# A change to a kernel

A Trainium2 kernel in Tile. Each change is traced through the code before it is run; then its result is given, and at the end why.

## The inputs

From the reference program:

~~~python
D_MODEL = 2048
BATCH = 1
SEQ = 1024
DEPTH = 1
D_MIX = D_MODEL
D_GMLP = D_MIX // 2
D_LRU = D_MIX - D_GMLP
CHUNK = 128
GMLP_HEAD_DIM = 128
N_GMLP_HEADS = D_GMLP // GMLP_HEAD_DIM
LRU_BLOCK = 128
N_LRU_BLOCKS = D_LRU // LRU_BLOCK
CONV_WIDTH = 4
LRU_C = 8.0
D_PLE = 256
EPS = 1e-6
D_IN_PROJ = 3 * D_GMLP + 2 * D_LRU
kernel_name = "hymba_gmlp_rglru_sandwich_ple"
_first_inputs = setup_inputs
_narrow_inputs = setup_inputs
~~~

The reference program's inputs, by name, type and shape:

~~~text
x: float32 [1, 1024, 2048]
p: float32 [1, 1, 1024, 256]
pre_g: float32 [1, 2048]
w_in: float32 [1, 2048, 5120]
gmlp_ln_g: float32 [1, 1024]
gmlp_ln_b: float32 [1, 1024]
gmlp_ws: float32 [1, 8, 128, 128]
gmlp_bs: float32 [1, 8, 128]
conv_w: float32 [1, 4, 1, 1024]
conv_b: float32 [1, 1024]
w_a: float32 [1, 8, 128, 128]
b_a: float32 [1, 8, 128]
w_x: float32 [1, 8, 128, 128]
b_x: float32 [1, 8, 128]
lam: float32 [1, 1024]
gmlp_out_g: float32 [1, 1024]
lru_out_g: float32 [1, 1024]
w_out: float32 [1, 2048, 2048]
post_g: float32 [1, 2048]
w_pe: float32 [1, 256, 2048]
w_pg: float32 [1, 2048, 2048]
~~~

## The kernel

This version passes the check below. Lines that stand in the diff are not repeated here, as marked.

~~~python
from contextlib import ExitStack
import concourse.bass as bass
import concourse.tile as tile
from concourse import mybir
from concourse.masks import make_identity
from concourse._compat import with_exitstack
F32 = mybir.dt.float32
F32R = mybir.dt.float32r
AF = mybir.ActivationFunctionType
ALU = mybir.AluOpType
P = 128
T = 1024
D = 2048
TH = 512
NH = 8
NC = 4
EPS = 1e-6
N_RAW = 5
N_HL = 3
N_ACT = 32
N_LD = 4
N_H = 10
_COLS = [("pre_g", 16), ("ln_g", 8), ("ln_b", 8), ("conv_w", 32), ("conv_b", 8), ("b_a", 8),
         ("b_x", 8), ("lam", 8), ("gmlp_out_g", 8), ("lru_out_g", 8), ("post_g", 16)]
_OFF = {}
_n = 0
for _name, _w in _COLS:
# ... lines 28 to 41 stand in the diff
    pool = ctx.enter_context(tc.tile_pool(name="work", bufs=1))
    zp = ctx.enter_context(tc.tile_pool(name="zp", bufs=8, space=bass.MemoryType.PSUM))
    dpool = ctx.enter_context(tc.tile_pool(name="spill", bufs=1, space=bass.MemoryType.DRAM))
    HALF = [slice(0, TH), slice(TH, T)]
    load, store = nc.sync, nc.scalar
    def dram(name, *shape):
        return dpool.tile(list(shape), F32, name=name)
    def quarters(name):
        return [[dram(f"{name}{q}_{c}", P, 2, TH) for c in range(NC)] for q in range(4)]
    xn_d, y_d, yn_d, o_d, h_d = (quarters(n) for n in ("xn", "y", "yn", "o", "h"))
    m_d = [[dram(f"m{h}_{j}", P, TH) for j in range(2)] for h in range(NH)]
    pe_d = [dram(f"pe{u}", P, 4, TH) for u in range(NH)]
    def parts(name, n, names):
        return [{k: dram(f"{name}{u}_{k}", P, TH) for k in names} for u in range(n)]
    cv = cpool.tile([P, NCOL], F32, name="cv")
    ones_r = cpool.tile([P, P], F32R, name="ones_r")
    ones = ones_r.bitcast(F32)
    ident = cpool.tile([P, P], F32, name="ident")
    def col(name, i):
        o = _OFF[name] + i
        return cv[:, o:o + 1]
    def t_raw():
        return pool.tile([P, T], F32, tag="raw", bufs=N_RAW, name="w_raw")
    def t_act(name, dtype=F32, shape=(P, 2, TH)):
        return pool.tile(list(shape), dtype, tag="act", bufs=N_ACT, name=name)
    def t_ld(name, shape=(P, 2, TH), dtype=F32):
        return pool.tile(list(shape), dtype, tag="ld", bufs=N_LD, name=name)
    def t_h(name):
        return pool.tile([P, TH], F32, tag="h", bufs=N_H, name=name)
    def t_halo(name):
        return pool.tile([P, TH + 3], F32, tag="h", bufs=N_H, name=name)
    def psum(name="z"):
        return zp.tile([P, TH], F32, tag="z", name=name)
    def sub(out, a, b, engine=None):
        (engine or nc.vector).tensor_tensor(out=out, in0=a, in1=b, op=ALU.subtract)
    def add(out, a, b, engine=None):
        (engine or nc.vector).tensor_tensor(out=out, in0=a, in1=b, op=ALU.add)
    def mul(out, a, b, engine=None):
        (engine or nc.vector).tensor_tensor(out=out, in0=a, in1=b, op=ALU.mult)
    def copy(out, src):
        nc.scalar.activation(out=out, in_=src, func=AF.Copy)
    def split(hi, lo, src):
        copy(hi, src)
        sub(lo, src, hi.bitcast(F32))
    def rsqrt_small(dst, src, n):
        s = cpool.tile([P, n], F32, tag=f"rs_s{n}", bufs=2, name="rs_s")
        nc.scalar.activation(out=s, in_=src, func=AF.Sqrt)
        nc.vector.reciprocal(out=dst, in_=s)
        mul(s, dst, dst)
        mul(s, s, src)
        nc.vector.tensor_scalar(out=s, in0=s, scalar1=-0.5, scalar2=1.5, op0=ALU.mult, op1=ALU.add)
        mul(dst, dst, s)
    def rms_small(accs, n, dst):
        m = dst.shape[1]
        ps = psum("g")
        for j in range(m):
            for i, acc in enumerate(accs):
                nc.tensor.matmul(ps[:, j:j + 1], lhsT=acc[:, j * P:(j + 1) * P], rhs=ones[:, 0:1],
                                 start=i == 0, stop=i == len(accs) - 1)
        v = cpool.tile([P, m], F32, tag=f"rms_v{m}", bufs=2, name="rms_v")
        nc.vector.tensor_scalar(out=v, in0=ps[:, 0:m], scalar1=1.0 / n, scalar2=EPS,
                                op0=ALU.mult, op1=ALU.add)
        rsqrt_small(dst, v, m)
    def spread(src, dst):
# ... lines 106 to 117 stand in the diff
        if first:
            nc.scalar.activation(out=acc, in_=src, func=AF.Square)
        else:
            tmp = t_h("sq") if tmp is None else tmp
            nc.scalar.activation(out=tmp, in_=src, func=AF.Square)
            add(acc, acc, tmp, nc.gpsimd)
    def norm_half(accs, n, name, j):
        small = cpool.tile([P, 4], F32, tag="small", bufs=4, name="small")
        rms_small(accs, n, small)
# ... lines 127 to 132 stand in the diff
        def put(self, v, c, src):
            a = t_act("a" + v + "h", F32R), t_act("a" + v + "l", F32R)
            split(a[0], a[1], src)
            self.made[v, c] = a
        def quarter(self, v, c):
            if (v, c) not in self.made:
                self.put(v, c, self.fetch({"11": 0, "12": 1, "21": 2, "22": 3}[v], c))
        def t12(self, c):
            if ("T1", c) in self.made:
                return
            x11, x12 = self.fetch(0, c), self.fetch(1, c)
            sub(x12, x12, x11)
            x22 = self.fetch(3, c)
# ... lines 146 to 166 stand in the diff
        def __init__(self, w, n, acts, turned=False):
            self.w, self.n, self.acts, self.turned = w, n, acts, turned
        def raw(self, q, j):
            t = t_raw()
            load.dma_start(out=t, in_=self.w[j, q])
            return t
        def hl(self, raw):
            hl = pool.tile([P, 2, T], F32R, tag="hl", bufs=N_HL, name="w_hl")
            split(hl[:, 0], hl[:, 1], raw)
            return hl
        def run(self, pss, v, hl, j, fresh=True):
            m = 8 // self.n
            for i in range(m):
                kp = j * m + i
                a = [x[:, kp % 2] for x in self.acts.made[v, kp // 2]]
                for n, (w, x) in enumerate(((0, 0), (1, 0), (0, 1))):
                    for u, ps in enumerate(pss):
                        if self.turned:
                            l, r = a[x][:, u * P:(u + 1) * P], hl[:, w, i * TH:(i + 1) * TH]
# ... lines 186 to 193 stand in the diff
            m = 8 // self.n
            return range(j * m // 2, (j * m + m + 1) // 2)
        def set1(self, p1, p2, u2, u4):
            tiles = range(self.n)
            pa = [psum() for _ in tiles]
            a11 = []
            for j in tiles:
                for c in self.chunks(j):
                    self.acts.quarter("11", c)
                a11.append(self.raw(0, j))
                self.run(pa, "11", self.hl(a11[-1]), j)
            self.each(p1, pa)
            pb = [psum() for _ in tiles]
            for j in tiles:
                for c in self.chunks(j):
# ... lines 209 to 239 stand in the diff
                    add(a12, a12, a11)
                    self.run(pa, "T3", self.hl(a11), j)
                    self.run(pb, "22", self.hl(a12), j)
# ... lines 243 to 257 stand in the diff
                self.run(pa, "T3", self.hl(a11), j)
# ... lines 259 to 272 stand in the diff
                self.run(pb, "22", self.hl(a12), j)
            self.each(p3, pb)
    def groups(w, sizes, acts):
        at = 0
        for n in sizes:
            yield at, Group(w[at:at + n], n, acts)
            at += n
    class First1:
        def __init__(self, d, at, done, turned=False):
            self.d, self.at, self.done, self.t = d, at, done, {}
        def p1(self, u, ps):
            self.t[u, 1] = t_h("c11")
            copy(self.t[u, 1], ps)
        def p2(self, u, ps):
            t = self.t[u, 1]
            add(t, t, ps)
            self.done(self.at + u, t)
        def u2(self, u, ps):
            self.t[u, 2] = t_h("u2")
            copy(self.t[u, 2], ps)
            store.dma_start(out=self.d[self.at + u]["u2"], in_=self.t[u, 2])
        def u4(self, u, ps, b):
            t = t_h("u4")
            if b is None:
                copy(t, ps)
            else:
                add(t, self.t[u, 2], b)
            store.dma_start(out=self.d[self.at + u]["u4"], in_=t)
        def run(self, group):
            group.set1(self.p1, self.p2, self.u2, self.u4)
    store.dma_start(out=cv, in_=cols)
    make_identity(nc, ident)
    nc.vector.tensor_scalar(out=ones_r, in0=ident, scalar1=0.0, scalar2=1.0, op0=ALU.mult, op1=ALU.add)
    cs = cpool.tile([P, 8], F32, name="cs")
    ncs = cpool.tile([P, 8], F32, name="ncs")
    def softplus8():
        lam = cv[:, _OFF["lam"]:_OFF["lam"] + 8]
        y, z, z2, q = (cpool.tile([P, 8], F32, name=f"lam_{n}") for n in ("y", "z", "z2", "q"))
        nc.scalar.activation(out=y, in_=lam, func=AF.Abs)
        nc.scalar.activation(out=y, in_=y, func=AF.Exp, scale=-1.0)
        nc.vector.tensor_scalar(out=z, in0=y, scalar1=2.0, scalar2=None, op0=ALU.add)
        nc.vector.reciprocal(out=z, in_=z)
        mul(z, z, y)
        mul(z2, z, z)
        nc.vector.memset(q, 1.0 / 19.0)
        for d in (17, 15, 13, 11, 9, 7, 5, 3, 1):
            mul(q, q, z2)
            nc.vector.tensor_scalar(out=q, in0=q, scalar1=1.0 / d, scalar2=None, op0=ALU.add)
        mul(q, q, z)
        nc.vector.tensor_scalar(out=z2, in0=lam, scalar1=-1.0, scalar2=0.0, op0=ALU.mult, op1=ALU.max)
        nc.vector.scalar_tensor_tensor(out=q, in0=q, scalar=2.0, in1=z2, op0=ALU.mult, op1=ALU.add)
        nc.vector.tensor_scalar(out=cs, in0=q, scalar1=8.0, scalar2=None, op0=ALU.mult)
        nc.vector.tensor_scalar(out=ncs, in0=q, scalar1=-8.0, scalar2=None, op0=ALU.mult)
    pa = []
    we_raw = [t_raw()]
    pr = []
    for k in range(2):
        pr.append(t_act("pr"))
        load.dma_start(out=pr[k], in_=pT[k].rearrange("p (j t) -> p j t", j=2))
        if k == 0:
            load.dma_start(out=we_raw[0], in_=w_e[0])
    for k in range(2):
        pa.append((t_act("pah", F32R), t_act("pal", F32R)))
        split(pa[k][0], pa[k][1], pr[k])
    xr = {}
    accx = [t_act("accx") for _ in range(2)]
    def load_x(q, c):
        xr[q, c] = t_act("xr")
        load.dma_start(out=xr[q, c], in_=xq[q, c])
    def square_x(q, c):
        j = q % 2
        if (q, c) in ((0, 0), (1, 0)):
            nc.scalar.activation(out=accx[j], in_=xr[q, c], func=AF.Square)
        else:
            tmp = t_ld("xsq")
            nc.scalar.activation(out=tmp, in_=xr[q, c], func=AF.Square)
            add(accx[j], accx[j], tmp, nc.gpsimd if j else nc.vector)
    order = [(q, c) for c in range(NC) for q in range(4)]
    rb = []
    def norm_x():
        for j in range(2):
            rb.append(norm_half([accx[j][:, 0], accx[j][:, 1]], D, "rb", j))
    def normed_x(q, c):
        for e in range(2):
            nc.vector.scalar_tensor_tensor(out=xr[q, c][:, e], in0=xr[q, c][:, e],
                                           scalar=col("pre_g", 8 * (q // 2) + 2 * c + e),
                                           in1=rb[q % 2], op0=ALU.mult, op1=ALU.mult)
        store.dma_start(out=xn_d[q][c], in_=xr[q, c])
    for n in range(4):
        if n:
            we_raw.append(t_raw())
            load.dma_start(out=we_raw[n], in_=w_e[n])
        for qc in order[6 * n:6 * n + 6]:
            load_x(*qc)
        hl = pool.tile([P, 2, T], F32R, tag="hl", bufs=N_HL, name="w_hl")
        split(hl[:, 0], hl[:, 1], we_raw[n])
        for qc in order[6 * n:6 * n + 6]:
            square_x(*qc)
        if n == 3:
            norm_x()
        for b in range(4 * n, 4 * n + 4):
            pss = [psum(), psum()]
            for k in range(2):
                o = ((b - 4 * n) * 2 + k) * P
                for i, (w, x) in enumerate(((0, 0), (1, 0), (0, 1))):
                    for j, ps in enumerate(pss):
                        nc.tensor.matmul(ps, lhsT=hl[:, w, o:o + P], rhs=pa[k][x][:, j],
                                         start=k == 0 and i == 0, stop=k == 1 and i == 2)
            for j, ps in enumerate(pss):
                t = t_h("pe")
                copy(t, ps)
                store.dma_start(out=pe_d[b % 8][:, 2 * (b // 8) + j], in_=t)
    softplus8()
    def fetch_x(q, c):
        t = t_ld("xn")
# ... lines 388 to 410 stand in the diff
    class LastV:
        def __init__(self):
            self.u = {}
        def tile_of(self, tb):
            if tb not in gv:
                gv[tb] = t_act("gv")
            return gv[tb]
        def gelu(self, tb, r):
            dst = self.tile_of(tb)[:, r]
            nc.scalar.activation(out=dst, in_=dst, func=AF.Gelu_apprx_tanh)
            nc.vector.bn_stats(out=st[:, tb, r], in_=dst)
# ... lines 422 to 429 stand in the diff
            add(self.tile_of(u + 4)[:, 1], self.u[u, "u4"], ps)
            self.gelu(u + 4, 1)
        def p74(self, u, ps):
            add(self.tile_of(u)[:, 1], self.u[u, "u2"], ps)
            self.gelu(u, 1)
        def p3(self, u, ps):
            add(self.tile_of(u + 4)[:, 0], self.u[u, "u4"], ps)
            self.gelu(u + 4, 0)
# ... lines 438 to 449 stand in the diff
        for h in range(4 * n, 4 * n + 4):
            o = (h - 4 * n) * P
            nc.vector.scalar_tensor_tensor(out=mb[:, h], in0=ps[:, o:o + P], scalar=col("ln_b", h),
                                           in1=mb[:, h], op0=ALU.mult, op1=ALU.add)
    mv = cpool.tile([P, 8, 2], F32, name="mv")
    var = cpool.tile([P, 8], F32, name="var")
    rv = cpool.tile([P, 8], F32, name="rv")
    for tb in range(8):
        nc.vector.bn_aggr(out=mv[:, tb], in_=st[:, tb].rearrange("p a b -> p (a b)"))
    nc.vector.tensor_scalar(out=var, in0=mv[:, :, 1], scalar1=EPS, scalar2=None, op0=ALU.add)
    rsqrt_small(rv, var, 8)
# ... lines 461 to 479 stand in the diff
        cw = [col("conv_w", 4 * b + j) for j in range(4)]
        nc.vector.tensor_scalar(out=xc, in0=xb[:, 3:], scalar1=cw[3], scalar2=col("conv_b", b),
                                op0=ALU.mult, op1=ALU.add)
        for j in (2, 1, 0):
# ... lines 484 to 509 stand in the diff
            b = self.b
            if j == 0:
                nc.vector.tensor_copy(out=self.xb[1][:, 0:3], in_=self.xb[0][:, TH:TH + 3])
            xc = conv(b, self.xb[j])
# ... lines 514 to 519 stand in the diff
                ps = psum("g")
                for m, (w, x) in enumerate(((wh, xch), (wh, xcl), (wl, xch))):
                    nc.tensor.matmul(ps, lhsT=w, rhs=x, start=m == 0, stop=m == 2)
                nc.scalar.activation(out=dst, in_=ps, func=AF.Sigmoid, bias=col(bias, b))
            th, q = t_h("th"), t_h("q")
            nc.scalar.activation(out=th, in_=r, func=AF.Tanh, scale=cs[:, b:b + 1])
            mul(i, i, xc)
            nc.scalar.activation(out=q, in_=g, func=AF.Sigmoid)
            mul(g, g, q)
            nc.scalar.activation(out=r, in_=r, func=AF.Exp, scale=ncs[:, b:b + 1])
            nc.scalar.activation(out=q, in_=r, func=AF.Square)
            nc.vector.scalar_tensor_tensor(out=th, in0=q, scalar=1.0, in1=th, op0=ALU.add, op1=ALU.mult)
            nc.scalar.activation(out=th, in_=th, func=AF.Sqrt)
            if j == 0:
                nc.vector.memset(th[:, 0:1], 1.0)
            mul(i, i, th)
            nc.vector.tensor_tensor_scan(out=q, data0=r, data1=i,
                                         initial=0.0 if j == 0 else self.carry,
                                         op0=ALU.mult, op1=ALU.add)
            if j == 0:
                self.carry = cpool.tile([P, 1], F32, tag="carry", bufs=2, name="carry")
                nc.vector.tensor_copy(out=self.carry, in_=q[:, TH - 1:TH])
# ... lines 542 to 550 stand in the diff
        def put(self, k):
            def f(u, ps):
# ... lines 553 to 574 stand in the diff
            mul(g, g, u)
            mul(m, m, g)
            store.dma_start(out=y_d[2 + j][h // 2][:, h % 2], in_=m)
            add_sq(acc[:, HALF[j]], m, h == 0, u)
        def p1(self, u, ps):
            self.u0 = t_h("u0")
            copy(self.u0, ps)
# ... lines 582 to 601 stand in the diff
        t = t_ld("y")
        if (q, c) in normed:
            load.dma_start(out=t, in_=yn_d[q][c])
            return t
# ... lines 606 to 613 stand in the diff
                                           scalar=col("gmlp_out_g" if i else "lru_out_g", 2 * c + e),
                                           in1=s, op0=ALU.mult, op1=ALU.mult)
        store.dma_start(out=yn_d[q][c], in_=t)
        return t
    acca = acc
    acc = cpool.tile([P, T], F32, tag="acco", name="acco")
    o_u = parts("ou", NH, ("u2", "u4"))
    started = set()
    def done_o(u, q, t, last=None):
        store.dma_start(out=o_d[q][u // 2][:, u % 2], in_=t)
        j = q % 2
        if last is not None:
            sq = t_h("sq")
            nc.scalar.activation(out=sq, in_=t, func=AF.Square)
            last.setdefault(j, []).append(sq)
# ... lines 629 to 634 stand in the diff
    class Last2:
# ... lines 636 to 651 stand in the diff
            t = self.t[u, "u4"]
            add(t, t, ps)
            self.done(self.at + u, 1, t)
        def run(self, group):
            group.set2(self.p7, self.p74, self.p3)
# ... lines 657 to 663 stand in the diff
    def fetch_h(q, c):
        t = t_ld("h")
        if (q, c) in normed_h:
            load.dma_start(out=t, in_=h_d[q][c])
            return t
        normed_h.add((q, c))
        i, j = q // 2, q % 2
# ... lines 671 to 678 stand in the diff
                                           in1=s_o[j], op0=ALU.mult, op1=ALU.mult)
        add(t, t, x, nc.gpsimd)
        store.dma_start(out=h_d[q][c], in_=t)
        return t
    acco = acc
# ... lines 684 to 695 stand in the diff
    ah2 = Acts(fetch_h)
    for at, g in groups(w_g2, C2, ah2):
        Last2(z_u, at, g.n, done_z).run(g)
def kernel(**inputs):
    import numpy as np
    import concourse.bacc as bacc
    from concourse.bass_utils import run_bass_kernel_spmd
    f = {k: np.asarray(v) for k, v in inputs.items()}
    def units(n1, n2, k1, k2, sizes):
        tiles = []
        at = 0
        for n in sizes:
            m = 8 // n
            for j in range(n):
                kq = []
                for w in (n1, n2):
                    for k in (k1, k2):
                        a = w[k + j * m * P:k + (j + 1) * m * P, at * P:(at + n) * P]
                        kq.append(a.reshape(m, P, n * P).transpose(1, 0, 2).reshape(P, T))
                tiles.append(np.stack(kq))
            at += n
        return np.stack(tiles)
    w_in = f["w_in"][0]
    w_out = f["w_out"][0]
    w_pg = f["w_pg"][0]
    u, v, ga, xb, gb = (w_in[:, 1024 * i:1024 * (i + 1)] for i in range(5))
    wv = []
    for j in range(4):
        wv.append(np.stack([v[k + 256 * j:k + 256 * (j + 1), n:n + 512].reshape(2, P, 512)
                            .transpose(1, 0, 2).reshape(P, T) for n in (0, 512) for k in (0, 1024)]))
    o_n = (w_out[:, :1024], w_out[:, 1024:], 1024, 0)
    g_n = (w_pg[:, :1024], w_pg[:, 1024:], 0, 1024)
    cols = {
        "pre_g": f["pre_g"][0].reshape(16, P).T,
        "ln_g": f["gmlp_ln_g"][0].reshape(8, P).T,
        "ln_b": f["gmlp_ln_b"][0].reshape(8, P).T,
        "conv_w": f["conv_w"][0].reshape(4, 8, P).transpose(2, 1, 0).reshape(P, 32),
        "conv_b": f["conv_b"][0].reshape(8, P).T,
        "b_a": f["b_a"][0].T,
        "b_x": f["b_x"][0].T,
        "lam": f["lam"][0].reshape(8, P).T,
        "gmlp_out_g": f["gmlp_out_g"][0].reshape(8, P).T,
        "lru_out_g": f["lru_out_g"][0].reshape(8, P).T,
        "post_g": f["post_g"][0].reshape(16, P).T,
    }
    arrays = {
# ... lines 742 to 749 stand in the diff
        "w_g2": units(*g_n, C2),
        "w_e": f["w_pe"][0].reshape(2, P, 4, 4, P).transpose(2, 1, 3, 0, 4).reshape(4, P, T),
        "wsT": f["gmlp_ws"][0].transpose(2, 0, 1),
        "w_ax": np.concatenate([f["w_a"][0], f["w_x"][0]], axis=2),
        "cols": np.concatenate([cols[n] for n, _ in _COLS], axis=1),
        "bs": f["gmlp_bs"][0].reshape(1, NH * P),
    }
    arrays = {k: np.ascontiguousarray(v) for k, v in arrays.items()}
    nc = bacc.Bacc("TRN2", target_bir_lowering=False, num_devices=1, dynamic_dma_scratch_size=1024)
    args = [nc.dram_tensor(k, v.shape, mybir.dt.from_np(v.dtype), kind="ExternalInput").ap()
            for k, v in arrays.items()]
    args.append(nc.dram_tensor("outq", (4, NH, P, TH), F32, kind="ExternalOutput").ap())
    with tile.TileContext(nc) as tc:
        block_kernel(tc, *args)
    r = run_bass_kernel_spmd(nc, [arrays], core_ids=[0])
    out = r.results[0]["outq"].reshape(2, 2, NH, P, TH)
    return np.ascontiguousarray(out.transpose(1, 4, 0, 2, 3).reshape(T, D)).reshape(1, T, D)
~~~

## The check

Each version is built for the chip and then run in the instruction-level simulator with its race detector on. The run must end, and the outputs must be finite and agree with the reference within bounds. A version can fail by a data race, a semaphore race, a deadlock, NaN or inf, wrong values, a read of memory that it has not written, or a refusal by the build. The simulator fills memory that was never written with NaN and refuses most reads of bytes that still belong to an earlier tile. Tile gives a tile its slot at its first write; tiles of one tag take their slots in the order in which the code first writes them, while other ready work may be reordered; a deadlock over slots is found when the kernel is built.

## Change 1, to the kernel above

~~~diff
--- before.py
+++ after.py
@@ -28,14 +28,15 @@
     _OFF[_name] = _n
     _n += _w
 NCOL = _n
-A_V = (4,)
+L1 = (1, 1, 1, 1, 4)
 ONES8 = (1,) * 8
-B1 = (4, 1, 1, 1, 1)
-B2 = (1,) * 6 + (2,)
-C1 = (4, 1, 1, 1, 1)
-C2 = (1,) * 8
+U1 = (2, 1, 1, 1, 1, 2)
+B1 = (4, 4)
+B2 = (2, 1, 1, 1, 1, 2)
+C1 = (4, 4)
+C2 = (2, 1, 1, 1, 1, 1, 1)
 @with_exitstack
-def block_kernel(ctx: ExitStack, tc: tile.TileContext, xq, pT, w_v, w_l, w_u, w_o1, w_o2, w_g1,
+def block_kernel(ctx: ExitStack, tc: tile.TileContext, xq, pT, w_v, w_l1, w_l2, w_u1, w_u2, w_o1, w_o2, w_g1,
                  w_g2, w_e, wsT, w_ax, cols, bs, outq):
     nc = tc.nc
     cpool = ctx.enter_context(tc.tile_pool(name="const", bufs=1))
@@ -106,12 +107,12 @@
         hi = cpool.tile([P, 4], F32R, tag="sp_hi", bufs=2, name="sp_hi")
         lo = cpool.tile([P, 4], F32R, tag="sp_lo", bufs=2, name="sp_lo")
         split(hi, lo, src)
-        dg = t_ld("diag", (P, 2, 4, P), F32R)
         ps = psum("g")
         for i, r in enumerate((hi, lo)):
-            nc.vector.tensor_tensor(out=dg[:, i], in0=ident.unsqueeze(1).broadcast_to([P, 4, P]),
+            dg = pool.tile([P, 4, P], F32R, tag="h", bufs=N_H, name="diag")
+            nc.vector.tensor_tensor(out=dg, in0=ident.unsqueeze(1).broadcast_to([P, 4, P]),
                                     in1=r.bitcast(F32).unsqueeze(2).broadcast_to([P, 4, P]), op=ALU.mult)
-            nc.tensor.matmul(ps, lhsT=ones_r, rhs=dg[:, i].rearrange("p a b -> p (a b)"),
+            nc.tensor.matmul(ps, lhsT=ones_r, rhs=dg.rearrange("p a b -> p (a b)"),
                              start=i == 0, stop=i == 1)
         copy(dst, ps)
     def add_sq(acc, src, first, tmp=None):
@@ -127,6 +128,13 @@
         dst = t_h(name)
         spread(small, dst)
         return dst
+    marks = []
+    def load_late(out, src, back=2):
+        ins = load.dma_start(out=out, in_=src)
+        if len(marks) >= back:
+            tc.add_manual_dep(ins.ins, marks[-back].ins.name,
+                              mybir.DependencyInfo(mybir.DependencyClass.Sync, mybir.DependencyReason.DATA),
+                              reason="load_late")
     class Acts:
         def __init__(self, fetch):
             self.fetch, self.made = fetch, {}
@@ -146,21 +154,22 @@
             sub(x22, x22, x12)
             self.put("T2", c, x22)
             self.put("T1", c, x12)
-        def t3(self, c, with22):
+        def t3(self, c):
             if ("T3", c) in self.made:
                 return
             x12, x22 = self.fetch(1, c), self.fetch(3, c)
             sub(x12, x22, x12)
             self.put("T3", c, x12)
-            if with22:
-                self.put("22", c, x22)
-        def t4(self, c):
+        def t34(self, c):
             if ("T4", c) in self.made:
                 return
+            x12, x22 = self.fetch(1, c), self.fetch(3, c)
+            sub(x12, x22, x12)
+            if ("T3", c) not in self.made:
+                self.put("T3", c, x12)
+            self.put("22", c, x22)
             x11, x21 = self.fetch(0, c), self.fetch(2, c)
             sub(x21, x21, x11)
-            x12, x22 = self.fetch(1, c), self.fetch(3, c)
-            sub(x12, x22, x12)
             sub(x21, x21, x12)
             self.put("T4", c, x21)
     class Group:
@@ -186,8 +195,10 @@
                         else:
                             o = (i * self.n + u) * P
                             l, r = hl[:, w, o:o + P], a[x]
-                        nc.tensor.matmul(ps, lhsT=l, rhs=r, start=fresh and kp == 0 and n == 0,
-                                         stop=kp == 7 and n == 2, skip_group_check=True)
+                        mm = nc.tensor.matmul(ps, lhsT=l, rhs=r, start=fresh and kp == 0 and n == 0,
+                                              stop=kp == 7 and n == 2, skip_group_check=True)
+                        if (kp, n, u) == (0, 0, 0):
+                            marks.append(mm)
         def each(self, f, *lists):
             return [f(u, *(x[u] for x in lists)) for u in range(self.n)]
         def chunks(self, j):
@@ -209,31 +220,36 @@
                     self.acts.quarter("21", c)
                 self.run(pb, "21", self.hl(self.raw(1, j)), j)
             self.each(p2, pb)
-            pb = [psum() for _ in tiles] if self.n > 1 else None
+            chained = self.n <= 2
+            pb = None if chained else [psum() for _ in tiles]
+            s1 = []
             for j in tiles:
                 for c in self.chunks(j):
                     self.acts.t12(c)
+                x11 = a11[j] if self.n == 1 else self.raw(0, j)
                 a21, a22 = self.raw(2, j), self.raw(3, j)
-                x11 = a11[j] if self.n == 1 else self.raw(0, j)
                 add(a21, a21, a22)
                 sub(a22, a21, x11)
                 self.run(pa, "T2", self.hl(a22), j, False)
-                if pb:
+                if chained:
+                    s1.append(a21)
+                else:
                     self.run(pb, "T1", self.hl(a21), j)
             self.each(u2, pa)
-            if pb:
+            if chained:
+                for j in tiles:
+                    self.run(pa, "T1", self.hl(s1[j]), j, False)
+                self.each(lambda u, ps: u4(u, ps, None), pa)
+            else:
                 self.each(u4, pa, pb)
-            else:
-                self.run(pa, "T1", self.hl(a21), 0, False)
-                self.each(lambda u, ps: u4(u, ps, None), pa)
         def set2(self, p7, p74, p3):
             tiles = range(self.n)
-            pa, pb = [psum() for _ in tiles], []
+            pa = [psum() for _ in tiles]
             if self.n > 2:
                 pb = [psum() for _ in tiles]
                 for j in tiles:
                     for c in self.chunks(j):
-                        self.acts.t3(c, True)
+                        self.acts.t34(c)
                     a11, a21, a12, a22 = (self.raw(q, j) for q in (0, 2, 1, 3))
                     sub(a11, a11, a21)
                     sub(a12, a12, a22, nc.gpsimd)
@@ -243,15 +259,13 @@
                 self.each(p7, pa)
                 self.each(p3, pb)
                 for j in tiles:
-                    for c in self.chunks(j):
-                        self.acts.t4(c)
                     self.run(pa, "T4", self.hl(self.raw(3, j)), j, False)
                 self.each(p74, pa)
                 return
             s3, a22 = [], []
             for j in tiles:
                 for c in self.chunks(j):
-                    self.acts.t3(c, False)
+                    self.acts.t3(c)
                 a11, a21 = self.raw(0, j), self.raw(2, j)
                 sub(a11, a11, a21)
                 s3.append(a11)
@@ -259,14 +273,12 @@
             self.each(p7, pa)
             for j in tiles:
                 for c in self.chunks(j):
-                    self.acts.t4(c)
+                    self.acts.t34(c)
                 a22.append(self.raw(3, j))
                 self.run(pa, "T4", self.hl(a22[-1]), j, False)
             self.each(p74, pa)
             pb = [psum() for _ in tiles]
             for j in tiles:
-                for c in self.chunks(j):
-                    self.acts.quarter("22", c)
                 a12 = self.raw(1, j)
                 sub(a12, a12, a22[j], nc.gpsimd)
                 add(a12, a12, s3[j])
@@ -388,23 +400,17 @@
         load.dma_start(out=t, in_=xn_d[q][c])
         return t
     def first_x(q, c):
-        if q % 2 == 0 and (q, c) in xr:
-            normed_x(q, c)
-            return xr.pop((q, c))
-        return fetch_x(q, c)
+        if (q, c) not in xr:
+            return fetch_x(q, c)
+        normed_x(q, c)
+        return xr.pop((q, c))
     ax1 = Acts(first_x)
     v_d, l_d = parts("v", 4, ("c11", "u2", "u4")), parts("l", NH, ("c11", "u2", "u4"))
     u_d = parts("u", NH, ("p7", "p74", "p3"))
     def keep(d):
         return lambda u, t: store.dma_start(out=d[u]["c11"], in_=t)
-    for c in range(NC):
-        ax1.quarter("11", c)
-    for c in range(NC):
-        for q in (1, 3):
-            normed_x(q, c)
-            xr.pop((q, c))
     First1(v_d, 0, keep(v_d)).run(Group(w_v, 4, ax1, True))
-    for at, g in groups(w_l, ONES8, ax1):
+    for at, g in groups(w_l1, L1, ax1):
         First1(l_d, at, keep(l_d)).run(g)
     ax2 = Acts(fetch_x)
     gv, st = {}, cpool.tile([P, 8, 2, 6], F32, name="st")
@@ -422,8 +428,8 @@
         def fetch(self, u):
             for k in ("u2", "u4"):
                 self.u[u, k] = t_h(k)
-                load.dma_start(out=self.u[u, k], in_=v_d[u][k])
-            load.dma_start(out=self.tile_of(u)[:, 0], in_=v_d[u]["c11"])
+                load_late(self.u[u, k], v_d[u][k])
+            load_late(self.tile_of(u)[:, 0], v_d[u]["c11"])
             self.gelu(u, 0)
         def p7(self, u, ps):
             self.fetch(u)
@@ -438,12 +444,12 @@
     lv = LastV()
     Group(w_v, 4, ax2, True).set2(lv.p7, lv.p74, lv.p3)
     ws = t_ld("ws", (P, NH, P))
-    load.dma_start(out=ws, in_=wsT)
+    load_late(ws, wsT)
     for h in range(NH):
         nc.gpsimd.affine_select(out=ws[:, h], in_=ws[:, h], compare_op=ALU.is_ge, fill=0.0,
                                 base=0, pattern=[[1, P]], channel_multiplier=-1)
     mb = t_ld("mb", (P, NH, P))
-    load.dma_start(out=mb, in_=bs.broadcast_to([P, NH * P]).rearrange("p (h t) -> p h t", h=NH))
+    load_late(mb, bs.broadcast_to([P, NH * P]).rearrange("p (h t) -> p h t", h=NH))
     for n in range(2):
         ps = psum("g")
         nc.tensor.matmul(ps, lhsT=ones, rhs=ws[:, 4 * n:4 * n + 4, :], start=True, stop=True)
@@ -461,19 +467,18 @@
     for tb in range(8):
         nc.vector.tensor_scalar(out=gv[tb], in0=gv[tb], scalar1=mv[:, tb, 0:1],
                                 scalar2=rv[:, tb:tb + 1], op0=ALU.subtract, op1=ALU.mult)
-    for j in range(2):
-        for h in range(NH):
-            ps = psum("g")
-            for i in range(4):
-                nc.tensor.matmul(ps[:, i * P:(i + 1) * P],
-                                 lhsT=gv[4 * j + i].rearrange("p a b -> p (a b)")[:, h * P:(h + 1) * P],
-                                 rhs=ws[:, h], start=True, stop=True)
-            m = t_h("m")
-            nc.vector.scalar_tensor_tensor(
-                out=m.rearrange("p (c t) -> p c t", c=4), in0=ps.rearrange("p (c t) -> p c t", c=4),
-                scalar=col("ln_g", h), in1=mb[:, h].unsqueeze(1).broadcast_to([P, 4, P]),
-                op0=ALU.mult, op1=ALU.add)
-            store.dma_start(out=m_d[h][j], in_=m)
+    def mix(h, j):
+        ps = psum("g")
+        for i in range(4):
+            nc.tensor.matmul(ps[:, i * P:(i + 1) * P],
+                             lhsT=gv[4 * j + i].rearrange("p a b -> p (a b)")[:, h * P:(h + 1) * P],
+                             rhs=ws[:, h], start=True, stop=True)
+        m = t_h("m")
+        nc.vector.scalar_tensor_tensor(
+            out=m.rearrange("p (c t) -> p c t", c=4), in0=ps.rearrange("p (c t) -> p c t", c=4),
+            scalar=col("ln_g", h), in1=mb[:, h].unsqueeze(1).broadcast_to([P, 4, P]),
+            op0=ALU.mult, op1=ALU.add)
+        store.dma_start(out=m_d[h][j], in_=m)
     acc = cpool.tile([P, T], F32, tag="acc", name="accb")
     def conv(b, xb):
         xc = t_h("xc")
@@ -484,26 +489,34 @@
             nc.vector.scalar_tensor_tensor(out=xc, in0=xb[:, j:j + TH], scalar=cw[j], in1=xc,
                                            op0=ALU.mult, op1=ALU.add)
         return xc
+    later = []
+    def do_later():
+        todo = later[:]
+        later.clear()
+        for f in todo:
+            f()
     class Lru:
         def __init__(self, b):
             self.b, self.xb, self.q = b, {}, None
             wg = cpool.tile([P, 2 * P], F32, tag="wg", bufs=1, name="wg")
-            load.dma_start(out=wg, in_=w_ax[b])
+            load_late(wg, w_ax[b])
             self.wgs = cpool.tile([P, 2, 2 * P], F32R, tag="wgs", bufs=1, name="wgs")
             split(self.wgs[:, 0], self.wgs[:, 1], wg)
             for j, k in enumerate(("c11", "u4")):
                 self.xb[j] = t_halo("xb")
-                load.dma_start(out=self.xb[j][:, 3:], in_=l_d[b][k])
+                load_late(self.xb[j][:, 3:], l_d[b][k])
             self.u2 = t_h("gb")
-            load.dma_start(out=self.u2, in_=l_d[b]["u2"])
+            load_late(self.u2, l_d[b]["u2"])
             nc.vector.memset(self.xb[0][:, 0:3], 0.0)
         def p7(self, u, ps):
             self.g1 = t_h("gb")
             add(self.g1, self.xb[1][:, 3:], ps)
+            do_later()
         def p74(self, u, ps):
             add(self.u2, self.u2, ps)
             self.half(0, self.u2)
         def p3(self, u, ps):
+            do_later()
             add(self.xb[1][:, 3:], self.xb[1][:, 3:], ps)
             self.half(1, self.g1)
         def half(self, j, g):
@@ -514,6 +527,9 @@
             xch = pool.tile([P, TH], F32R, tag="h", bufs=N_H, name="xch")
             xcl = pool.tile([P, TH], F32R, tag="h", bufs=N_H, name="xcl")
             split(xch, xcl, xc)
+            later.append(lambda: self.rest(j, g, xc, xch, xcl))
+        def rest(self, j, g, xc, xch, xcl):
+            b = self.b
             r, i = t_h("r"), t_h("i")
             for n, (dst, bias) in enumerate(((r, "b_a"), (i, "b_x"))):
                 wh, wl = self.wgs[:, 0, n * P:(n + 1) * P], self.wgs[:, 1, n * P:(n + 1) * P]
@@ -542,9 +558,6 @@
             mul(q, q, g)
             store.dma_start(out=y_d[j][b // 2][:, b % 2], in_=q)
             add_sq(acc[:, HALF[j]], q, b == 0, th)
-    for at, g in groups(w_l, ONES8, ax2):
-        l = Lru(at)
-        g.set2(l.p7, l.p74, l.p3)
     class FirstU:
         def __init__(self, h):
             self.d = u_d[h]
@@ -553,22 +566,29 @@
                 t = t_h(k)
                 copy(t, ps)
                 store.dma_start(out=self.d[k], in_=t)
+                do_later()
             return f
-    for at, g in groups(w_u, ONES8, ax2):
-        f = FirstU(at)
-        g.set2(f.put("p7"), f.put("p74"), f.put("p3"))
+    for at in range(NH):
+        l, f = Lru(at), FirstU(at)
+        Group(w_l2[at:at + 1], 1, ax2).set2(l.p7, l.p74, l.p3)
+        if at < 2:
+            for h in range(NH):
+                mix(h, at)
+        Group(w_u2[at:at + 1], 1, ax2).set2(f.put("p7"), f.put("p74"), f.put("p3"))
+    do_later()
     s_b = [norm_half([acc[:, c]], D // 2, "s_b", j) for j, c in enumerate(HALF)]
     acc = cpool.tile([P, T], F32, tag="acc", name="acca")
     class LastU:
         def __init__(self, h):
-            self.h, self.t, self.m = h, {}, []
-            for k in ("p74", "p7", "p3"):
-                self.t[k] = t_h(k)
-                load.dma_start(out=self.t[k], in_=u_d[h][k])
+            self.h = h
+        def part(self, k):
+            t = t_h(k)
+            load_late(t, u_d[self.h][k])
+            return t
         def gated(self, j, u, g):
             h = self.h
             m = t_h("m")
-            load.dma_start(out=m, in_=m_d[h][j])
+            load_late(m, m_d[h][j])
             nc.scalar.activation(out=u, in_=u, func=AF.Gelu_apprx_tanh)
             mul(m, m, u)
             nc.scalar.activation(out=u, in_=g, func=AF.Sigmoid)
@@ -582,20 +602,19 @@
         def p2(self, u, ps):
             add(self.u0, self.u0, ps)
         def u2(self, u, ps):
-            g = self.t["p74"]
+            g = self.part("p74")
             add(g, g, ps)
             self.gated(0, self.u0, g)
         def u4(self, u, ps, b):
-            u1, g1 = self.t["p3"], self.t["p7"]
+            u1, g1 = self.part("p3"), self.part("p7")
             add(g1, g1, ps)
             add(u1, u1, ps)
             self.gated(1, u1, g1)
     ax3 = Acts(fetch_x)
-    for at, g in groups(w_u, ONES8, ax3):
-        for c in range(NC):
-            ax3.quarter("11", c)
-        l = LastU(at)
-        g.set1(l.p1, l.p2, l.u2, l.u4)
+    for at, g in groups(w_u1, U1, ax3):
+        ls = [LastU(at + n) for n in range(g.n)]
+        each = [lambda n, *a, k=k: getattr(ls[n], k)(n, *a) for k in ("p1", "p2", "u2", "u4")]
+        g.set1(*each)
     s_a = {}
     normed = set()
     def fetch_y(q, c):
@@ -606,8 +625,6 @@
         normed.add((q, c))
         load.dma_start(out=t, in_=y_d[q][c])
         i, j = q // 2, q % 2
-        if i and j not in s_a:
-            s_a[j] = norm_half([acca[:, HALF[j]]], D // 2, "s_a", j)
         s = s_a[j] if i else s_b[j]
         for e in range(2):
             nc.vector.scalar_tensor_tensor(out=t[:, e], in0=t[:, e],
@@ -629,6 +646,8 @@
             return
         add_sq(acc[:, HALF[j]], t, j not in started)
         started.add(j)
+    for j in range(2):
+        s_a[j] = norm_half([acca[:, HALF[j]]], D // 2, "s_a", j)
     ay1 = Acts(fetch_y)
     for at, g in groups(w_o1, B1, ay1):
         First1(o_u, at, lambda u, t: done_o(u, 0, t)).run(g)
@@ -636,16 +655,17 @@
         def __init__(self, d, at, n, done):
             self.at, self.done = at, done
             self.t = {}
-            for u in range(n):
-                for k in ("u4", "u2"):
-                    self.t[u, k] = t_h(k)
-                    load.dma_start(out=self.t[u, k], in_=d[at + u][k])
+            self.d = d
+        def part(self, u, k):
+            t = self.t[u, k] = t_h(k)
+            load_late(t, self.d[self.at + u][k])
+            return t
         def p7(self, u, ps):
             t = t_h("c22")
-            add(t, self.t[u, "u4"], ps)
+            add(t, self.part(u, "u4"), ps)
             self.done(self.at + u, 3, t)
         def p74(self, u, ps):
-            t = self.t[u, "u2"]
+            t = self.part(u, "u2")
             add(t, t, ps)
             self.done(self.at + u, 2, t)
         def p3(self, u, ps):
@@ -657,7 +677,7 @@
     ay2 = Acts(fetch_y)
     last_sq = {}
     for at, g in groups(w_o2, B2, ay2):
-        last = last_sq if at == 6 else None
+        last = last_sq if at + g.n == NH else None
         Last2(o_u, at, g.n, lambda u, q, t: done_o(u, q, t, last)).run(g)
     s_o = {}
     normed_h = set()
@@ -671,8 +691,6 @@
         x = t_ld("x2")
         load.dma_start(out=x, in_=xq[q, c])
         load.dma_start(out=t, in_=o_d[q][c])
-        if j not in s_o:
-            s_o[j] = norm_half([acco[:, HALF[j]], *last_sq[j]], D, "s_o", j)
         for e in range(2):
             nc.vector.scalar_tensor_tensor(out=t[:, e], in0=t[:, e],
                                            scalar=col("post_g", 8 * i + 2 * c + e),
@@ -684,12 +702,14 @@
     z_u = parts("zu", NH, ("u2", "u4"))
     def done_z(u, q, t):
         ph = t_ld("ph")
-        load.dma_start(out=ph[:, 0], in_=pe_d[u][:, q])
-        load.dma_start(out=ph[:, 1], in_=h_d[q][u // 2][:, u % 2])
+        load_late(ph[:, 0], pe_d[u][:, q])
+        load_late(ph[:, 1], h_d[q][u // 2][:, u % 2])
         nc.scalar.activation(out=t, in_=t, func=AF.Sigmoid)
         mul(t, t, ph[:, 0])
         add(t, t, ph[:, 1])
         store.dma_start(out=outq[q, u], in_=t)
+    for j in range(2):
+        s_o[j] = norm_half([acco[:, HALF[j]], *last_sq[j]], D, "s_o", j)
     ah1 = Acts(fetch_h)
     for at, g in groups(w_g1, C1, ah1):
         First1(z_u, at, lambda u, t: done_z(u, 0, t)).run(g)
@@ -742,8 +762,10 @@
         "xq": f["x"][0].T.reshape(2, 4, 2, P, 2, TH).transpose(0, 4, 1, 3, 2, 5).reshape(4, 4, P, 2, TH),
         "pT": f["p"][0, 0].T.reshape(2, P, T),
         "w_v": np.stack(wv),
-        "w_l": units(xb, gb, 0, 1024, ONES8),
-        "w_u": units(u, ga, 0, 1024, ONES8),
+        "w_l1": units(xb, gb, 0, 1024, L1),
+        "w_l2": units(xb, gb, 0, 1024, ONES8),
+        "w_u1": units(u, ga, 0, 1024, U1),
+        "w_u2": units(u, ga, 0, 1024, ONES8),
         "w_o1": units(*o_n, B1),
         "w_o2": units(*o_n, B2),
         "w_g1": units(*g_n, C1),
~~~

### Trace

1. The diff, hunk by hunk.
   - Constants: `A_V` goes, `L1` and `U1` come, `B1`, `B2`, `C1`, `C2` change. Two more weight arguments.
   - `spread`: `dg` moves from tag `ld` to two `h` tiles.
   - `load_late` and `marks`: loads gain a dependency on an earlier matmul.
   - `Acts`: `t3` is reduced, `t34` makes T3, 22 and T4 (tag `act`).
   - `Group.run` records matmuls; `set1` changes its PSUM use (tag `z`, 8 banks).
   - `first_x`: the normalising pre-loop over quarters 1 and 3 is removed, and any `xr` tile (tag `act`) is returned directly.
   - `LastV`, `ws`, `mb`: late loads. `mix` becomes a function, called inside the Lru loop.
   - `Lru`: gate work is deferred through `later` (tag `h`). U and L groups interleave.
   - `LastU`, `Last2`: parts are loaded on demand. `s_a`, `s_o` move before their groups.
   - Host arrays are split.

2. Arguments. `w_v, w_l1, w_l2, w_u1, w_u2, w_o1` replaces `w_v, w_l, w_u, w_o1`, and the dict has the four new entries after `w_v` in that order. L1 sums to 8, U1 to 8, B1 to 8, B2 to 8, C1 to 8, C2 to 8. `units` uses `m = 8 // n` with n in 1, 2, 4. The number of tiles per array is the sum of the sizes, and `w[at:at + n]` addresses it consistently. This closes.

3. `spread`. A `diag` tile is 4 × 128 × 4 = 2048 bytes, which fits an `h` slot (the halo tile is 515 × 4 = 2060 bytes). Each `dg` is written by one `tensor_tensor` and read by one matmul. `ones_r` is written before any call. This closes.

4. Tag `act` in the first phase, 32 slots (`N_ACT = 32`, unchanged in the diff). `pr` takes 2, `pa` 4, `accx` 2, and `xr` 16, since `load_x` does `xr[q, c] = t_act("xr")` for all of `order`. The peak there is at most 24, so the loads fit. `pr`, `pa` and `accx` have no reader after the embedding matmuls and `norm_x`. What is live at the end is the 16 `xr` tiles.

5. The first group, `Group(w_v, 4, ax1, True)` in `set1`. With n = 4, m = 2, and `chunks(j)` is `range(j, j + 1)`, so each trip takes one chunk.
   - "11" trips: `fetch(0, c)` normalises and pops `xr[0, c]`, and `put` makes two `act` tiles. Afterwards 12 `xr` tiles and 8 made tiles are live: 20.
   - "21" trips: `xr[2, c]` goes, two come per chunk. Afterwards 8 `xr` and 16 made: 24.
   So far nothing overflows.

6. Question: does `t12` still fit, now that quarters 1 and 3 come from `xr` rather than from an `ld` tile? Before, the removed lines `for q in (1, 3): normed_x(q, c)` and `xr.pop((q, c))` freed all eight, and `fetch_x` supplied `t_ld("xn")`. Now `if (q, c) not in xr` is false for (1, c) and (3, c), so `x12` and `x22` are the `act` tiles themselves. `x11` still comes from `fetch_x`, because (0, c) was popped.

7. `t12` by hand. The order is `sub(x12, x12, x11)`, `sub(x22, x22, x12)`, `put("T2", c, x22)`, `put("T1", c, x12)`. A put writes `hi` by `copy(hi, src)`, then `lo` by `sub(lo, src, hi.bitcast(F32))`, so `src` is alive until `lo` has been written.
   - c = 0: 24 live. T2 adds 2 (26), `x22` frees (25), T1 adds 2 (27), `x12` frees (26).
   - c = 1: 28, 27, 29, 28.
   - c = 2: 30, 29, 31, 30.
   - c = 3: T2 adds 2 (32), `x22` frees (31), T1 `hi` takes the 32nd slot, and T1 `lo` needs a 33rd.
   At that moment the holders are 11: 8, 21: 8, T2: 8, T1 of c 0 to 2: 6, T1 `hi` of c = 3: 1, and `xr[1, 3]`: 1. The sum is 32.

8. Question: can one of those 32 be freed without the blocked `lo`? `xr[1, 3]` cannot, because its last reader is the instruction that writes `lo`. The 30 other parts and `hi` all belong to `ax1`, which is used again by `for at, g in groups(w_l1, L1, ax1)`, with five groups whose runs read "11", "21", "T2" and "T1". A part is free only when its last reader, in the fifth group, has run.

9. Question: could the scheduler run the later groups' "11" matmuls ahead, so that a "11" tile frees? Every group ends in a T1 run that reads chunk 3, which needs `lo`.
   - Group 0 holds four banks in its second `pb`, all waiting on that run. The four `pa` banks do free after `u2`.
   - The first L1 group (n = 1) keeps its `pa` bank because `chained` puts T1 on `pa` too. So do the second, third and fourth.
   - With four such banks taken there is no bank for the fourth one's `pb`, let alone the four `pa` banks of the fifth group.
   - The `hl` slots stop it earlier: tag `hl` has `N_HL` = 3. Group 0's last T1 `hl` waits on `lo`, and each n = 1 group's T1 `hl` waits on it as well, so all three are held after two more groups.
   The fifth group's "11" run, which comes last, is never reached. The wait closes on itself: `lo` waits for a slot, `xr[1, 3]` for `lo`, and the others for readers behind `lo`.

10. The previous form checked against the same count: 16 parts of 11 and 21 plus 16 of T1 and T2 make exactly 32, with `x12` and `x22` in `ld`. The constant 32 therefore had no spare slot, and the change adds one tile at the last put.

11. Remaining places. `t34` in the v group: T3, 22 and T4 make 6 × 4 = 24 parts, plus 8 `gv` tiles, 32 in all, with inputs in `ld`. That fits. `ld` in `t34`: `x12`, `x22`, `x11`, `x21` are four tiles against `N_LD = 4`, and each frees within the call.

12. `h` in Lru: at `rest(0)` the live tiles are `xb[1]`, `g1`, `u2`, `xc`, `xch`, `xcl`, `r`, `i`, then `th` and `q`: 10 of 10, with `xb[0]` freed after its convolution. `xch` and `xcl` free after the gate matmuls. `rest(1)` runs in FirstU's first `do_later`, before the next `Lru` rewrites `wgs`, so it closes.

13. `load_late` adds an edge from a load to a matmul two marks earlier in program order, so it points backwards only. `s_a` and `s_o` are made before `fetch_y` and `fetch_h` read them, and `last_sq` is filled for `at + g.n == NH`, which is the last B2 group (at = 6, n = 2), as in the earlier code. These close.

14. Weighing. Only step 7 fails, and it does not depend on timing: tag `act` needs 33 slots at the fourth chunk of `t12`, with no releasing instruction reachable. Since slot waits are resolved while the kernel is built, the forecast is a deadlock over `act` slots found at the build.

Verdict before the run: it deadlocks (chance of passing: 5 in 100).

### Result

The version deadlocked.

~~~text
DeadlockException: Deadlock detected!
Tile xn_2580 (needed by I-2581, InstDMACopy from kernel.py::400) is waiting for a slot of tag 'ld' of pool 'work' (bufs=4); all of that tag's slots are held by xn_2490, xn_2492, xn_2505, xn_2578.
Tile aT1l_1340 (needed by I-1342, InstTensorTensor from kernel.py::77) is waiting for a slot of tag 'act' of pool 'work' (bufs=32); all of that tag's slots are held by a11h_776, a11h_812, a11h_848, a11h_884, a11l_777, a11l_813, a11l_849, a11l_885, a21h_1004, a21h_1040, a21h_932, a21h_968, a21l_1005, a21l_1041, a21l_933, a21l_969, aT1h_1099, aT1h_1179, aT1h_1259, aT1h_1339, aT1l_1100, aT1l_1180, aT1l_1260, aT2h_1095, aT2h_1175, aT2h_1255, aT2h_1335, aT2l_1096, aT2l_1176, aT2l_1256, aT2l_1336, xr_425.
Tile w_hl_1562 (needed by I-1563, InstActivation from kernel.py::83) is waiting for a slot of tag 'hl' of pool 'work' (bufs=3); all of that tag's slots are held by w_hl_1378, w_hl_1499, w_hl_1529.
Tile w_raw_1722 (needed by I-1723, InstDMACopy from kernel.py::180) is waiting for a slot of tag 'raw' of pool 'work' (bufs=5); all of that tag's slots are held by w_raw_1560, w_raw_1592, w_raw_1623, w_raw_1625, w_raw_1690.
If the tiles on a line above must be live at the same time, raise bufs= for their tag or give some of them another tag.
  line 784, in kernel: with tile.TileContext(nc) as tc:
~~~

## Trying a fix

Steps 7 to 9 found it: aT1l_1340 is the 33rd `act` tile, and the holders list xr_425 beside 31 `ax1` parts. The `ld`, `hl` and `raw` lines are waits behind it. A repair must free the `xr` tile of quarter 1 before T1 is split.

~~~diff
--- before.py
+++ after.py
@@ -150,9 +150,9 @@
                 return
             x11, x12 = self.fetch(0, c), self.fetch(1, c)
-            sub(x12, x12, x11)
+            sub(x11, x12, x11)
             x22 = self.fetch(3, c)
-            sub(x22, x22, x12)
+            sub(x22, x22, x11)
             self.put("T2", c, x22)
-            self.put("T1", c, x12)
+            self.put("T1", c, x11)
         def t3(self, c):
             if ("T3", c) in self.made:
~~~

The difference now lies in `x11`, an `ld` tile, so `xr[1, 3]` is free after its subtraction and store. At c = 3 the `act` count runs 30, 29, 31, 30, 32, exactly the limit. Values are unchanged, and `ld` still peaks at four in `fetch_h`. The first deadlock hid everything later: ten `h` slots in `Lru.rest`, five `raw` slots in `set2`, and the `load_late` edges. By count these fit, without much room. Chance of passing: 83 in 100.

The patched version passed the check.

The pass confirms that the earlier source release suffices and that no second deadlock lay behind it; it was a simulator pass, not a run on a chip. The patch cures the fault and keeps all of the change. In the v group it gives up a little `ld` room: `x11` now holds its slot until T1 has been split. Where `x12` is an `ld` tile as well, the two only change places, since `x12` is now free after its subtraction. Two sentences of the try go too far. Freeing the `xr` tile is one repair and not the only kind: the message names a larger `bufs` or another tag as well. And counted in program order, as `act` was, `t12` with `fetch_h` needs three `ld` slots (`x11`, the next `h` tile and its `x2`), so four is the limit of the tag and not the need. `act` still has no spare slot at the last put.

## Why change 1 failed

A tile's slot is free only after its last use, so a source of a put that is itself an `act` tile counts beside the tiles that the put makes, against the limit that the code sets with `N_ACT`. In the earlier kernel the same `t12` lines were safe, because the loop ending in `xr.pop((q, c))` left `x12` and `x22` to `t_ld("xn")`.

On a chip. The build stops while the instructions are being ordered, so no program exists and nothing reaches a chip.

The trace in hindsight. The forecast was right, and step 7 decided it. A side claim is false: step 9, "all three are held after two more groups". The message has `hl` already full when `w_hl_1562` is needed. From the raw numbers, 1560, 1592 and the pair 1623 and 1625, that is likely the second L1 group's first `hl`. The holders are then likely group 0's last T1 and the first L1 group's T2 and T1, so one more group suffices. That T2 likely waits because the first L1 group's `c11` comes after group 0's blocked `u4` in tag `h`. The cycle stands. The result settles the doubt in steps 8 and 9 whether anything could free a slot. Step 12's "10 of 10" is an upper count: `xch` and `xcl` free after the gate matmuls, which come before `th` and `q`, and `xc` is last read before `q` is written, so program order needs seven `h` slots at once in `rest(0)`. The pass of the patched version shows that the slots of steps 11 and 12 suffice, not that each count is exact.

To carry over. When a change makes a fetch return a tile from the same tag that its result is put into, recount that tag at the put where most tiles are live, here the last, with the source still live; writing an in-place difference into the operand of another tag can save the slot.
